# A change to a kernel

A Trainium2 kernel in raw Bass. Each change is traced through the code before it is run; then its result is given, and at the end why.

## The inputs

From the reference program:

~~~python
D_MODEL = 2048
BATCH = 1
SEQ = 256
DEPTH = 1
DEC_BATCH = 1
DEC_SEQ = 64
PAST_LEN = 256
CHUNK = 64
M_HEADS = 8
M_DK = 128
M_DV = 128
F_BIAS = 3.0
A_HEADS = 8
A_KV = 2
A_DH = 128
I_HEADS = 8
I_DH = 64
TOPK_MAX = 256
Q_BLOCK = 128
N_MEM = 256
C_HEADS = 4
C_DH = 256
N_BRANCH = 3
BRANCH_W = 1024
D_FF = 5632
CONV_W = 3
ROPE_THETA = 500000.0
ROPE_FRAC = 4
EPS = 1e-6
NEG = -1e30
IN_SPLITS = (M_HEADS * M_DK, M_HEADS * M_DK, M_HEADS * M_DV, M_HEADS * M_DV, M_HEADS, M_HEADS,
             A_HEADS * A_DH, A_KV * A_DH, A_KV * A_DH, I_HEADS * I_DH, I_DH, I_HEADS,
             C_HEADS * C_DH, N_BRANCH * D_MODEL)
IN_WIDTH = sum(IN_SPLITS)
kernel_name = "hybrid_mlstm_dsa_memxattn_convffn_step"
_drawn_inputs = setup_inputs
def setup_inputs(seed: int = 0) -> dict:
    key = jax.random.key(seed)
    ks = jax.random.split(key, 28)
    f32 = jnp.float32
    def nrm(k, shape, scale=1.0):
        return jax.random.normal(k, shape, f32) * scale
    F2 = 2 * D_FF
    return {
        "x_prompt": nrm(ks[0], (BATCH, SEQ, D_MODEL)),
        "x_sample": nrm(ks[1], (DEC_BATCH, DEC_SEQ, D_MODEL)),
        "mem_prompt": nrm(ks[2], (BATCH, N_MEM, D_MODEL)),
        "cache_dsa_k": nrm(ks[3], (DEPTH, DEC_BATCH, PAST_LEN, A_KV, A_DH)),
        "cache_dsa_v": nrm(ks[4], (DEPTH, DEC_BATCH, PAST_LEN, A_KV, A_DH)),
        "cache_dsa_kidx": nrm(ks[5], (DEPTH, DEC_BATCH, PAST_LEN, I_DH)),
        "state_mlstm_C": nrm(ks[6], (DEPTH, DEC_BATCH, M_HEADS, M_DV, M_DK), M_DK ** -0.5),
        "state_mlstm_n": nrm(ks[7], (DEPTH, DEC_BATCH, M_HEADS, M_DK), M_DK ** -0.5),
        "state_mlstm_m": nrm(ks[8], (DEPTH, DEC_BATCH, M_HEADS)),
        "state_ffn_conv": nrm(ks[9], (DEPTH, DEC_BATCH, CONV_W - 1, F2)),
        "cache_mem_k": nrm(ks[10], (DEPTH, DEC_BATCH, N_MEM, C_HEADS, C_DH)),
        "cache_mem_v": nrm(ks[11], (DEPTH, DEC_BATCH, N_MEM, C_HEADS, C_DH)),
        "g_mix": 1.0 + nrm(ks[12], (DEPTH, D_MODEL), 0.05),
        "w_in": nrm(ks[13], (DEPTH, D_MODEL, IN_WIDTH), D_MODEL ** -0.5),
        "b_igate": nrm(ks[14], (DEPTH, M_HEADS), 0.1),
        "b_fgate": F_BIAS + nrm(ks[15], (DEPTH, M_HEADS), 0.5),
        "w_branch": nrm(ks[16], (DEPTH, N_BRANCH, BRANCH_W, D_MODEL), BRANCH_W ** -0.5),
        "w_out": nrm(ks[17], (DEPTH, D_MODEL, D_MODEL), D_MODEL ** -0.5),
        "g_mem": 1.0 + nrm(ks[18], (DEPTH, D_MODEL), 0.05),
        "w_mem_kv": nrm(ks[19], (DEPTH, D_MODEL, 2 * C_HEADS * C_DH), D_MODEL ** -0.5),
        "g_ffn": 1.0 + nrm(ks[20], (DEPTH, D_MODEL), 0.05),
        "w_up": nrm(ks[21], (DEPTH, D_MODEL, F2), D_MODEL ** -0.5),
        "conv_w": nrm(ks[22], (DEPTH, CONV_W, F2), CONV_W ** -0.5),
        "conv_b": nrm(ks[23], (DEPTH, F2), 0.02),
        "w_down": nrm(ks[24], (DEPTH, D_FF, D_MODEL), D_FF ** -0.5),
        "g_final": 1.0 + nrm(ks[25], (D_MODEL,), 0.05),
    }
def setup_inputs(seed=0):
    import zlib
    import numpy as np
    out = dict(_drawn_inputs(seed))
    spreads = {}
    factors = {'conv_b': 4.487}
    for name, (base, spread) in spreads.items():
        noise = np.random.default_rng([zlib.crc32(name.encode()), seed]).standard_normal(out[name].shape)
        drawn = base * np.exp(spread * noise) if base else spread * noise
        out[name] = __import__('jax').numpy.asarray(drawn.astype(out[name].dtype))
    for name, factor in factors.items():
        out[name] = (out[name] * factor).astype(out[name].dtype)
    return out
~~~

## The kernel

This version passes the check below. Parts that the changes do not touch are left out, as marked.

~~~python
from contextlib import ExitStack, contextmanager
import numpy as np
import concourse.bass as bass
from concourse import mybir
F32 = mybir.dt.float32
F32R = mybir.dt.float32r
ACT = mybir.ActivationFunctionType
ALU = mybir.AluOpType
AX = mybir.AxisListType
ds = bass.ds
P = 128
D = 2048
TP, TS = 256, 64
T = TP + TS
PAST = 256
SS = PAST + TS
CH = 64
NCH = T // CH
KT = D // P
# ... lines 20 to 25 left out
EPS = 1e-6
# ... lines 27 to 31 left out
O_AQ = O_IF + 16
O_AK = O_AQ + 1024
O_AV = O_AK + 256
O_IQ = O_AV + 256
O_IKW = O_IQ + 512
O_CQ = O_IKW + 72
O_G = O_CQ + 1024
WIN = O_G + 3 * D
RING = 4
UK = 8
LEAD = 2
U_C, T_C = 0, 0
U_B, T_B = U_C + CHD * 12, T_C + CHD * 3
U_A, T_A = U_B + 18, T_B + 9
U_Q, T_Q = U_A + MH * 8, T_A + MH * 4
U_G, T_G = U_Q + AH * 2, T_Q + AH
U_O, T_O = U_G + KT * 9, T_G + KT * 6
U_F, T_F = U_O + KT * 2, T_O + KT
UF_G, TF_G = GT * 4 + KT * 2, GT * 2 + KT
UNITS = U_F + GROUPS * UF_G
# ... lines 52 to 57 stand in the diff
XW = X_I + CH
BRANCHES = (0, 2, 1)
KV_UNITS = [u for n in range(4) for u in (("k", 0, n), ("v", 0, 2 * n), ("k", 1, n), ("v", 0, 2 * n + 1))]
KV_UNITS += [("k", 2, n) for n in range(4)] + [("v", 1, n) for n in range(8)] + [("k", 3, n) for n in range(4)]
KV_LAST = {(kind, h): j for j, (kind, h, n) in enumerate(KV_UNITS)}
U_CQ, T_CQ = len(KV_UNITS), CHD
MEM_SUM, MEM_ROW, X_SUM, X_ROW = 12, 14, 19, 21
WARM = 24
C_SLOTS = {2: (("scores", 0),), 3: (("probs", 0),), 4: (("values", 0), ("scores", 1)), 5: (("probs", 1),),
           6: (("values", 1), ("scores", 2)), 7: (("probs", 2),), 8: (("values", 2), ("scores", 3)), 9: (("probs", 3),),
           10: (("values", 3),)}
C_V_SPLITS = {2: 0, 3: 1, 5: 2, 7: 3}
C_TURNED = (0, 2, 5, 7, 10)
I_PROMPT, I_ADDED = (0, 2, 6, 8, 12), (0, 4, 10, 14, 20)
C_ID, C_ONE, C_TRI = 0, 128, 256
C_COS128, C_SIN128, C_COS64, C_SIN64 = (384 + n * T for n in range(4))
C_ADM = 384 + 4 * T
CW = C_ADM + KEYS
C_FIRST = 384
SWAP128 = [(n + 16) % 32 for n in range(32)]
SWAP64 = [(n + 8) % 16 if n < 16 else n for n in range(32)]
SHIFT8 = [n + 8 if n < 8 else n for n in range(32)]
def shape_tables():
# ... lines 81 to 86 left out
    for d, oc, os in ((128, C_COS128, C_SIN128), (64, C_COS64, C_SIN64)):
        r, half = d // 4, d // 8
        inv = np.float32(500000.0) ** (-np.arange(half, dtype=np.float32) * np.float32(2.0) / np.float32(r))
        ang = pos[:, None] * inv.astype(np.float32)[None, :]
        for p in range(P):
            q = p % d
            c[p, oc:oc + T] = np.cos(ang[:, q % half]) if q < r else 1.0
            sign = -1.0 if q < half else 1.0
            c[p, os:os + T] = sign * np.sin(ang[:, q % half]) if q < r else 0.0
# ... lines 96 to 99 left out
class Steps:
    def __init__(self, eng, sem):
        self.eng, self.sem, self.n, self.base = eng, sem, 0, 0
    def did(self, ins):
        ins.then_inc(self.sem, 1)
        self.n += 1
    def settle(self):
        self.eng.wait_ge(self.sem, self.base + self.n)
# ... lines 108 to 137 left out
def layer(nc, a, o):
    with ExitStack() as ctx:
# ... lines 140 to 142 left out
        R_XN = R_RING + 3 * RING * UK * P * 4
        R_BC = R_XN + 2 * KT * T * 4
        R_BA = R_BC + 2 * 8 * T * 4
# ... lines 146 to 201 left out
        cqs = wc("c_q_sample", [3, 2, TS])
# ... lines 203 to 261 left out
        qs = wp("q_sample", [2, 2, TS])
# ... lines 263 to 292 left out
        fnv = wf("ffn_norm_var", [3, T])
        hg = at("h_scaled", R_BA, [KT, TP])
        hgs = at("h_scaled_sample", R_BA + KT * TP * 4, [KT, TS])
        ytok = at("y_tokens", R_XN, [3, D])
        gates = nc.dram_tensor("gate_scratch", (MH, 2, XW), F32, kind="Internal").ap()
        psum = [ctx.enter_context(nc.psum_tensor(f"bank{n}", [P, 512], F32)) for n in range(8)]
        G, M = psum[0:2], psum[2:8]
        y_banks = M[0:5] + G
# ... lines 301 to 310 left out
        act_own, dve_own = sem("act_own"), sem("dve_own")
# ... lines 312 to 316 left out
        sums, variances, roots = sem("sums"), sem("variances"), sem("roots")
# ... lines 318 to 329 left out
        i_lg, i_relu, i_acc, i_key = (sem("i_" + n) for n in ("logits", "relu", "score", "sample_keys"))
        g_0, g_f8, g_l, g_a, g_X, g_xo, g_mo = (sem("g_" + n) for n in ("zeros", "f_rows", "ln", "ig_minus_b", "rows",
                                                                         "rows_out", "m_out"))
        a_dm, a_De, a_s0, a_vn, a_sd, a_tok, a_s1, a_dn, a_hn, a_hT, a_co, a_cn, a_ga, a_hi, a_lo, a_out = (
            sem("a_" + n) for n in ("masked", "decays", "scores", "v_tokens", "decayed", "values", "states", "denominators",
                                    "h_tokens", "h_turned", "C_prompt", "C_sample", "gated", "hi", "lo", "C_out"))
        g_e = sem("g_exp_minus_m")
        a_de, a_ds = [sem(f"a_rows_in{e}") for e in range(2)], sem("a_pair_in")
        a_tri = sem("a_pair_mask")
        q_pl, q_vh, q_vl = (sem("q_" + n) for n in ("pT_lo", "v_hi", "v_lo"))
        r_own, q_sw, q_rope, q_sc, q_nm, q_exp, q_pn, q_pt, q_pT, q_pv, q_hi, q_lo = (
            sem("q_" + n) for n in ("rotating", "swapped", "roped", "scores", "negmax", "exp", "probs",
                                    "transposes", "pT", "values", "hi", "lo"))
        m_sum, m_hi, m_lo = (sem("m_" + n) for n in ("sum", "hi", "lo"))
        f_us, f_ext, f_c0, f_conv, f_th, f_y, f_hi, f_lo, f_rms = (
            sem("f_" + n) for n in ("state", "ext", "tap2", "conv", "tanh", "y", "hi", "lo", "rms"))
        h_sq, h_sum, h_hi, h_lo, h_g, h_last = (sem("h_" + n) for n in ("square", "square_sum", "hi", "lo", "scaled", "last_tile"))
        y_T, y_act, y_dve, y_out, u_out = (
            sem(n) for n in ("y_transposed", "y_tokens_act", "y_tokens_dve", "y_out", "u_out"))
        KD = (UK, GT - UK)
# ... lines 350 to 360 stand in the diff
        def kv_stored(eng):
            eng.wait_ge(c_ko, 16 * CHD)
            eng.wait_ge(c_vo, 16 * CHD)
        block = ctx.enter_context(nc.Block())
        @block.sync
        def _(sp):
            def mem_chunk(n):
                sp.dma_start(memT[:, 4 * n:4 * n + 4, :].rearrange("p k t -> p (k t)"),
                             a["memT"][:, n * 4 * NMEM:(n + 1) * 4 * NMEM]).then_inc(mem_in[n], 16)
            def x_chunk(n):
                sp.dma_start(xT[:, 4 * n:4 * n + 4, :].rearrange("p k t -> p (k t)"),
                             a["xT"][:, n * 4 * T:(n + 1) * 4 * T]).then_inc(x_in[n], 16)
            def columns():
                sp.dma_start(ccols[:, :, :].rearrange("p j f -> p (j f)"), a["conv_cols"]).then_inc(rows_in, 16)
                sp.dma_start(mcol[0:MH, :], a["m_state_col"]).then_inc(rows_in, 16)
                sp.dma_start(gbias[0:MH, :], a["if_bias"]).then_inc(rows_in, 16)
            def identity():
                sp.dma_start(K[:, 0:C_FIRST], a["tables"][:, 0:C_FIRST]).then_inc(ident_in, 16)
            def tables():
                sp.dma_start(K[:, C_FIRST:CW], a["tables"][:, C_FIRST:CW]).then_inc(tables_in, 16)
            def load(pl, j, src, n=UK):
                sp.wait_ge(w_lo, pl.free(j))
                sp.sem_inc(sp_passed, 1)
                sp.dma_start(raw[:, pl.slot(j), 0:n, :].rearrange("p k c -> p (k c)"), src).then_inc(raw_in[pl.slot(j)], 16)
# ... lines 385 to 387 left out
            sp.dma_start(raw[:, pl.slot(0), :, :].rearrange("p k c -> p (k c)"), a["w_mem"][0]).then_inc(raw_in[pl.slot(0)], 16)
# ... lines 389 to 404 left out
            with sp.Fori(1, MH) as h:
# ... lines 406 to 408 left out
            with sp.Fori(0, AH // 2) as i:
# ... lines 410 to 412 left out
            with sp.Fori(0, KT // 4) as i:
# ... lines 414 to 416 left out
                        load_unit(pl, 9 * n + j, a["w_in"], i * 24 + (4 * CHD + 18 + 8 * MH + 2 * AH + 6 * n + j))
                    for m in range(3):
                        load_unit(pl, 9 * n + 6 + m, a["w_branch"], i * 12 + (3 * n + m))
            with sp.Fori(0, KT // 2) as i:
                pl = place(U_O, T_O, i, 4, 2)
                for j in range(4):
                    load_unit(pl, j, a["w_out"], i * 4 + j)
            for g in range(GROUPS):
                with sp.Fori(0, GT) as f:
                    pl = place(U_F + g * UF_G, T_F + g * TF_G, f, 4, 2)
                    for j in range(4):
                        load_unit(pl, j, a["w_up"], f * 4 + (4 * g * GT + j))
                pl = place(U_F + g * UF_G + 4 * GT, T_F + g * TF_G + 2 * GT)
                parts = ((0, UK * P), (UK * P, GT * P))
                for part, (c0, c1) in enumerate(parts):
                    for e in range(2):
                        load(pl, 2 * part + e, a["w_down"][g * KT + e][:, c0:c1], KD[part])
                with sp.Fori(1, KT // 2) as i:
                    pl = place(U_F + g * UF_G + 4 * GT, T_F + g * TF_G + 2 * GT, i, 4, 2)
                    for e in range(2):
# ... lines 437 to 443 stand in the diff
            sp.wait_ge(b_kio, 48)
# ... lines 445 to 451 stand in the diff
            pe.sem_inc(c_pv, 2)
            def multiply(pl, t, units, n, m=P, parts=None, each=None, c0=0, between=None):
                b = pl.bank(t)
                pe.wait_ge(bank_read[b], pl.bank_free(t))
                out = G[b][0:m, c0:n]
                for un, (j, hi, lo, k0, nk) in enumerate(units):
                    if un and parts is not None:
                        pe.wait_ge(*parts)
                    if un and between is not None:
                        between()
                    pe.wait_ge(w_lo, pl.through(j))
                    for k in range(nk):
                        if each is not None:
                            pe.wait_ge(*each(k0 + k))
                        h, l = whi[:, pl.slot(j), k, 0:m], wlo[:, pl.slot(j), k, 0:m]
                        pe.matmul(out, h, hi[:, k0 + k, c0:n], start=un == 0 and k == 0, stop=False)
                        pe.matmul(out, h, lo[:, k0 + k, c0:n], start=False, stop=False)
                        last = pe.matmul(out, l, hi[:, k0 + k, c0:n], start=False,
                                         stop=un == len(units) - 1 and k == nk - 1)
                    last.then_inc(w_used, 1)
            def tile_x(pl, t, j, each=None, c0=0):
                multiply(pl, t, [(j, xhi, xlo, 0, UK), (j + 1, xhi, xlo, UK, UK)], T, each=each, c0=c0)
            def k_unit(pl, head, j, un):
                h, l = v_units(whi, pl.slot(j)), v_units(wlo, pl.slot(j))
                for k in range(4):
                    k_ = 4 * un + k
                    if j == 0:
# ... lines 479 to 481 left out
                        for e in range(2):
                            out, c = K_BANKS[head][e], slice(e * P, e * P + P)
# ... lines 484 to 486 left out
                        for e in range(2):
                            out, c = K_BANKS[head][e], slice(e * P, e * P + P)
# ... lines 489 to 492 left out
                    for e in range(2):
                        c = slice(e * P, e * P + P)
# ... lines 495 to 505 left out
            def v_unit(pl, j, un):
                h, l = (w[:, pl.slot(j), :, :].rearrange("p (k four) c -> p k (four c)", four=4) for w in (whi, wlo))
                pe.wait_ge(w_hi, pl.split(j))
                for k in range(2):
                    k_ = 2 * un + k
                    for m in range(2):
                        tok = slice(m * P, m * P + P)
# ... lines 513 to 532 left out
            def c_scores(h):
                pe.wait_ge(c_kl, h + 1)
                pe.wait_ge(c_ql, 2 * h + 2)
                for t in range(2):
                    tok, out = slice(t * P, t * P + P), M[1][:, t * NMEM:(t + 1) * NMEM]
# ... lines 538 to 554 left out
            def c_values(h):
# ... lines 556 to 561 left out
                for d in range(2):
                    b = M[3 + d]
                    c = slice(d * P, d * P + P)
# ... lines 565 to 568 left out
                    for r in (1, 0) if h % 2 else ():
                        x = T - TS * r
                        for m in range(2):
                            last = mm(b[:, x:x + TS], cv[r][:, m, c], c_pTs[:, m, TS * r:TS * r + TS], m == 0, m == 1)
# ... lines 573 to 604 left out
            for t in range(9):
                tile_x(pl, t, 2 * t, c0=CH if 1 <= t < 5 else 0)
                for name, h in C_SLOTS.get(2 * CHD + t, ()):
                    stages[name](h)
                if t == 4:
# ... lines 610 to 612 left out
                    for u in range(3):
                        n = P if u < 2 else TS
# ... lines 615 to 688 left out
            for t in range(4):
                tile_x(pl, t, 2 * t)
                if t == 0:
# ... lines 692 to 696 left out
                    for j in range(2):
                        for u in range(2):
                            turn(M[0][:, u * 256 + j * P:u * 256 + j * P + P], vraw[:, j, u * P:u * P + P])
                        last = turn(M[1][0:TS, j * P:j * P + P], vraw[:, j, TP:T])
# ... lines 701 to 747 left out
            def q_values(i):
                j = i // 2
                v = slice(j * P, j * P + P)
# ... lines 751 to 754 left out
                for u, (out, r) in enumerate(((both, slice(0, TP)), (both[:, :, P:TP], slice(TP, KEYS)))):
# ... lines 756 to 815 left out
                    for e in range(2):
                        b = pl.bank(e)
                        if part == 0:
                            pe.wait_ge(bank_read[b], pl.bank_free(e))
                        elif e == 0:
                            pe.wait_ge(f_lo, GT * (g + 1) + 1)
                        j = 2 * part + e
                        pe.wait_ge(w_lo, pl.through(j))
                        for k in range(KD[part]):
                            h, l = whi[:, pl.slot(j), k, :], wlo[:, pl.slot(j), k, :]
                            y = part * KD[0] + k
                            pe.matmul(G[b][:, 0:T], h, yhi[:, y, :], start=part == 0 and k == 0, stop=False)
                            pe.matmul(G[b][:, 0:T], h, ylo[:, y, :], start=False, stop=False)
                            last = pe.matmul(G[b][:, 0:T], l, yhi[:, y, :], start=False,
                                             stop=part == 1 and k == KD[1] - 1)
                        last.then_inc(w_used, 1)
                with pe.Fori(1, KT // 2) as i:
                    pl = place(U_F + g * UF_G + 4 * GT, T_F + g * TF_G + 2 * GT, i, 4, 2)
                    for e in range(2):
                        multiply(pl, e, [(2 * e, yhi, ylo, 0, KD[0]), (2 * e + 1, yhi, ylo, KD[0], KD[1])], T)
            pl = place(UNITS - 4, T_END - 2)
            def y_turns(n0, n1):
                for n in range(n0, n1):
# ... lines 839 to 845 stand in the diff
                        x = hg[:, 4 * q + k, u * P:u * P + P] if u < 2 else hgs[:, 8 * q + 2 * k:8 * q + 2 * k + 2, :].rearrange("p k t -> p (k t)")
                        last = pe.transpose(y_banks[n % 7][:, k * P:k * P + P], x, ident)
                    last.then_inc(y_T, 1)
            ones = K[:, C_ONE:C_ONE + 1]
            pe.wait_ge(h_sum, 2 * KT + 1)
            for u in range(3):
                mm(M[5][:, u:u + 1], hacc[:, u * P:u * P + P], ones, u == 0, False)
            for u in range(3):
                pe.wait_ge(h_sq, 2 * KT + u)
                last = mm(M[5][:, u:u + 1], h2_all[:, u * P:u * P + P], ones, False, u == 2)
            last.then_inc(sums, 1)
            y_turns(0, len(Y_BATCHES))
        @block.scalar
        def _(act):
            act.dma_start(gcols[:, :, :].rearrange("p g k -> p (g k)"), a["gain_cols"]).then_inc(gains_in, 16)
            act.sem_inc(f_us, 1)
            act.sem_inc(bank_read[0], 1)
            act.sem_inc(bank_read[1], 1)
            def split(pl, *units):
                for j in units:
                    j += LEAD
                    act.wait_ge(raw_in[pl.slot(j)], pl.loads(j))
                    act.wait_ge(w_used, pl.free(j))
                    act.copy(whi[:, pl.slot(j), :, :], raw[:, pl.slot(j), :, :]).then_inc(w_hi, 1)
# ... lines 870 to 874 left out
            def root(done, n, v):
                act.wait_ge(variances, done)
                act.activation(v[:, 1, 0:n], v[:, 0, 0:n], ACT.Sqrt).then_inc(roots, 1)
            def mem_his(n):
                for k in (2 * n, 2 * n + 1):
                    act.activation(mhi[:, k, :], memT[:, k, :], ACT.Identity, scale=gcols[:, 1, k:k + 1]).then_inc(mm_hi, 1)
# ... lines 881 to 941 left out
            def c_his(h):
                for d in range(2):
                    act.wait_ge(c_pv, h * 2 + (d + 3))
                    if h % 2:
                        act.copy(bhi[2][:, h * 2 - 2 + d, TP:T], M[3 + d][:, T:T + TS])
                    n = T if h % 2 else TP
                    act.copy(bhi[2][:, h * 2 + d, 0:n], M[3 + d][:, 0:n]).then_inc(c_hi, 1)
            def v_tokens(p):
                act.wait_ge(t_inv, 1)
                act.wait_ge(w_used, pl.through(KV_LAST["v", p]))
                for m in range(2):
                    act.activation(mv[:, 2 * p:2 * p + 2, m, :], G[m][:, :].rearrange("p (h c) -> p h c", h=2), ACT.Identity,
                                   scale=mnv[:, m:m + 1]).then_inc(bank_read[m], 1)
            def v_done(p):
                for m in range(2):
                    act.wait_ge(bank_read[m], pl.bank_read(2 * p + m))
                act.sem_inc(c_mvn, 2)
            after = {0: (lambda: mem_squares(0),), 1: (lambda: mem_chunk(1),), 2: (lambda: mem_squares(1),),
                     4: (lambda: mem_chunk(2),), 6: (lambda: mem_squares(2),), 8: (lambda: mem_chunk(3),),
                     9: (lambda: mem_squares(3),), 12: (lambda: root(1, 2, nvar),), 16: (lambda: v_tokens(0),),
                     19: (lambda: root(2, 3, nvar),)}
# ... lines 963 to 998 left out
            for t in range(9):
# ... lines 1000 to 1010 left out
                if t == 0:
                    act.wait_ge(b_if, 1)
                    act.activation(g_i[0:MH, :], ifw[0:MH, :], ACT.Identity, bias=gbias[0:MH, 0:1])
                    act.wait_ge(g_f8, 1)
                    act.activation(g_f[0:MH, :], fsh[0:MH, :], ACT.Identity, bias=gbias[0:MH, 1:2]).then_inc(act_own, 1)
# ... lines 1016 to 1048 left out
            def a_tokens_scaled(h):
                act.wait_ge(a_dn, h + 1)
                for u in range(3 if h % 2 else 2):
                    last = act.activation(hn[:, u, :], M[4][:, u * (P + 1):u * (P + 1) + P], ACT.Identity, scale=den[:, 4 + u:5 + u])
# ... lines 1053 to 1065 left out
            def a_head(i, h, e, lo, stored):
                pl = head(i, e)
                for t in range(4):
                    split(pl, 2 * t, 2 * t + 1)
                    if t == 0:
# ... lines 1071 to 1077 left out
                        else:
# ... lines 1079 to 1082 left out
                            act.copy(vns[0:TS, :], M[1][0:TS, 0:256]).then_inc(b_v, 1)
# ... lines 1084 to 1106 left out
            def q_exps(i):
                act.wait_ge(q_nm, i + 1)
                for e in range(2):
                    for u, keys in enumerate((slice(0, P), slice(P, KEYS))):
# ... lines 1111 to 1179 left out
            def last_square():
                act.wait_ge(h_sum, 2 * KT + 1)
                for u in range(3):
                    act.wait_ge(h_last, u + 1)
                    t = slice(u * P, u * P + X_ROWS[u])
                    act.activation(h2[:, t], hT[:, KT - 1, t], ACT.Square).then_inc(h_sq, 1)
            for k0, k1, done in ((0, 2, hT_in), (2, KT, hT_rest)):
                act.dma_start(hT[:, k0:k1, :].rearrange("p k t -> p (k t)"), a["xT"][:, k0 * T:k1 * T]).then_inc(done, 16)
            with act.Fori(0, KT // 2) as i:
                pl = place(U_O, T_O, i, 4, 2)
                for e in range(2):
                    split(pl, 2 * e, 2 * e + 1)
                    square(pl, e, i * 2 + e, i * 2 + (e + 1))
                    act.activation(xhi[:, i * 2 + e, :], hT[:, i * 2 + e, :], ACT.Identity,
                                   scale=gcols[:, 2, ds(i * 2 + e, 1)]).then_inc(h_hi, 1)
            def conv_inputs(pl, e, pair, col):
# ... lines 1196 to 1198 left out
                act.activation(cbuf[:, e, 0:T + 2], ext[:, e, 2:E2], ACT.Identity, scale=ccols[:, 2, ds(col, 1)],
# ... lines 1200 to 1205 left out
            def up(g, f, first):
# ... lines 1207 to 1211 left out
                elif g == 0:
                    root(3, T, fnv)
# ... lines 1214 to 1218 left out
            def h_tail(pl, e, k, last=False):
# ... lines 1220 to 1223 left out
                act.activation(hg[:, k, :], hT[:, k, 0:TP], ACT.Identity, scale=gcols[:, 3, ds(k, 1)])
                act.activation(hgs[:, k, :], hT[:, k, TP:T], ACT.Identity, scale=gcols[:, 3, ds(k, 1)]).then_inc(h_g, 1)
            for g in range(GROUPS):
                up(g, 0, True)
                with act.Fori(1, GT) as f:
                    up(g, f, False)
                y_part(GT - 1, g * GT + (GT - 1))
                u0, t0 = U_F + g * UF_G + 4 * GT, T_F + g * TF_G + 2 * GT
                if g < GROUPS - 1:
                    with act.Fori(0, KT // 2) as i:
                        split(place(u0, t0, i, 4, 2), 0, 1, 2, 3)
            pl = place(u0, t0)
            split(pl, 0, 1, 2, 3)
            h_tail(pl, 0, 0)
            with act.Fori(1, KT // 2 - 1) as i:
                pl = place(u0, t0, i, 4, 2)
                split(pl, 0, 1)
                h_tail(place(u0 - 4, t0 - 2, i, 4, 2), 1, i * 2 - 1)
                split(pl, 2, 3)
                h_tail(pl, 0, i * 2)
            pl = place(UNITS - 4, T_END - 2)
            split(pl, 0, 1)
            h_tail(place(UNITS - 8, T_END - 4), 1, KT - 3)
            act.activation(fnv[:, 1, 8:9], fnv[:, 2, 8:9], ACT.Sqrt)
# ... lines 1248 to 1262 stand in the diff
            dve.memset(zeros[:, :, :].bitcast(F32), 0.0).then_inc(t_zero, 1)
            dve.sem_inc(w_lo, RING)
            dve.sem_inc(c_lo, 2)
            for s_ in (m_sum, m_lo, f_y, f_lo):
                dve.sem_inc(s_, 1)
            f32 = lambda ap: ap.bitcast(F32)
            def split(pl, *units):
                for j in units:
                    j += LEAD
                    dve.wait_ge(w_hi, pl.split(j))
                    dve.tensor_tensor(wlo[:, pl.slot(j), :, :], raw[:, pl.slot(j), :, :],
                                      f32(whi[:, pl.slot(j), :, :]), ALU.subtract).then_inc(w_lo, 1)
            def read_tile(pl, t, j, out, m=P, n=T):
                dve.wait_ge(w_used, pl.through(j))
                b = pl.bank(t)
                dve.tensor_copy(out, G[b][0:m, 0:n]).then_inc(bank_read[b], 1)
            def lo_part(out, x, hi, done):
                dve.tensor_tensor(out, x, f32(hi), ALU.subtract).then_inc(done, 1)
            def rms(which, n, total, v):
                dve.tensor_scalar(v[:, 0, 0:n], total, 1.0 / D, EPS, ALU.mult, ALU.add).then_inc(variances, 1)
                dve.wait_ge(roots, which + 1)
                own.did(dve.reciprocal(v[:, 2, 0:n], v[:, 1, 0:n]))
                own.settle()
                own.did(dve.scalar_tensor_tensor(v[:, 1, 0:n], v[:, 2, 0:n], -0.5, v[:, 2, 0:n], ALU.mult, ALU.mult))
                own.settle()
                own.did(dve.tensor_tensor(v[:, 1, 0:n], v[:, 1, 0:n], v[:, 0, 0:n], ALU.mult))
                own.settle()
                own.did(dve.scalar_tensor_tensor(v[:, 2, 0:n], v[:, 1, 0:n], 1.5, v[:, 2, 0:n], ALU.add, ALU.mult))
# ... lines 1291 to 1295 left out
            def square_part(n):
                dve.wait_ge(t_sq, n + 1)
                x = sq[:, n % 2, :, :].rearrange("p k t -> p (k t)")
                own.did(dve.tensor_tensor(x[:, 0:512], x[:, 0:512], x[:, 512:1024], ALU.add))
                own.settle()
                dve.tensor_tensor(sq_part[:, n, 0:NMEM], x[:, 0:NMEM], x[:, NMEM:512], ALU.add).then_inc(t_red, 1)
            def square_sum():
                dve.wait_ge(t_red, 4)
                own.did(dve.tensor_tensor(sq_part[:, 0:2, 0:NMEM], sq_part[:, 0:2, 0:NMEM], sq_part[:, 2:4, 0:NMEM], ALU.add))
                own.settle()
                dve.tensor_tensor(sq_sum[:, 0, 0:NMEM], sq_part[:, 0, 0:NMEM], sq_part[:, 1, 0:NMEM], ALU.add).then_inc(t_sum, 1)
            def inverse_columns(n, widths):
                cols = len(widths)
                dve.wait_ge(t_tot, n + 1)
                rms(n, cols, M[n][:, 0:cols], nvar)
                own.settle()
# ... lines 1312 to 1321 left out
            def inverse_row(n, out, width):
                dve.wait_ge(t_row, n + 1)
                own.did(dve.tensor_copy(out[:, :], M[n][:, 0:width]))
                own.settle()
                if n == 0:
                    dve.sem_inc(t_minv, 1)
            def k_features(h):
# ... lines 1329 to 1337 left out
                own.settle()
                for e in range(2):
                    own.did(dve.tensor_tensor(kf[:, h, e, :], kf[:, h, e, :], K_BANKS[h][e][:, 0:NMEM], ALU.add))
                own.settle()
# ... lines 1342 to 1356 left out
            for n in range(2):
                dve.wait_ge(w_hi if n else hi_first, 1)
                u = slice(4 * n, 4 * n + 4)
# ... lines 1360 to 1365 left out
            def c_softmax(h):
# ... lines 1367 to 1372 left out
                own.settle()
                dve.tensor_scalar(c_st[:, 1, 0:n], c_st[:, 0, 0:n], -1.0 / 16, None, ALU.mult).then_inc(c_nm, 1)
                dve.wait_ge(c_exp, h + 1)
                own.did(dve.reciprocal(c_st[:, 3, 0:n], c_st[:, 2, 0:n]))
                own.settle()
# ... lines 1378 to 1394 left out
            def c_q_lo(n):
# ... lines 1396 to 1402 left out
                dve.sem_inc(bank_read[b], 1)
            def c_los(h):
                for d in range(2):
                    dve.wait_ge(c_hi, h * 2 + (d + 1))
                    if h % 2:
                        k = h * 2 - 2 + d
                        dve.tensor_tensor(blo[2][:, k, TP:T], M[3 + d][:, T:T + TS], f32(bhi[2][:, k, TP:T]), ALU.subtract)
                    n = T if h % 2 else TP
                    lo_part(blo[2][:, h * 2 + d, 0:n], M[3 + d][:, 0:n], bhi[2][:, h * 2 + d, 0:n], c_lo)
            after = {0: (lambda: square_part(0),), 1: (lambda: mem_los(2), lambda: mem_los(3)), 2: (lambda: square_part(1),),
# ... lines 1413 to 1416 left out
                     19: (lambda: inverse_columns(1, (P, P, TS)),), 20: (lambda: k_features(2),),
# ... lines 1418 to 1437 left out
            def m_rows():
# ... lines 1439 to 1441 left out
                own.settle()
                own.did(dve.tensor_tensor_scan(mrow[0:MH, 0:TP], lf[0:MH, 0:TP], g_i[0:MH, 0:TP], 0.0, ALU.add, ALU.max))
                own.did(dve.tensor_tensor_scan(mrow[0:MH, TP:T], lf[0:MH, TP:T], g_i[0:MH, TP:T], mcol[0:MH, 0:1],
                                               ALU.add, ALU.max))
            parts = ((0, X_0, 0, TP), (1, X_0 + CH, CH, TP), (0, X_2, P, TP), (1, X_2 + CH, P + CH, TP), (0, X_4, TP, T))
            def b_rows():
                for half, x, t0, t1 in parts:
                    own.did(dve.tensor_tensor_scan(xr[0:MH, half, x:x + t1 - t0], lf[0:MH, t0:t1], zrow[0:MH, t0:t1],
                                                   0.0, ALU.add, ALU.add))
                own.settle()
            def a_rows():
                for half, x, t0, t1 in parts:
                    last = dve.tensor_tensor(arow[0:MH, t0:t0 + CH], g_i[0:MH, t0:t0 + CH], xr[0:MH, half, x:x + CH],
                                             ALU.subtract)
                own.did(last)
                dve.sem_inc(dve_passed, 1)
                own.settle()
                own.did(dve.tensor_copy(mrow[0:MH, T:T + CH], mrow[0:MH, TP:T]))
                own.did(dve.tensor_copy(arow[0:MH, T:T + CH], arow[0:MH, TP:T]))
                own.settle()
                dve.sem_inc(g_a, 1)
                for half in range(2):
                    own.did(dve.scalar_tensor_tensor(xr[0:MH, half, X_I:XW], xr[0:MH, 0, X_4:X_E], mcol[0:MH, 0:1],
                                                     mrow[0:MH, TP:T], ALU.add, ALU.subtract))
                own.settle()
            def x_rows():
                for half, x, t0, t1 in parts:
                    y = xr[0:MH, half, x:x + t1 - t0]
                    last = dve.tensor_tensor(y, y, mrow[0:MH, t0:t1], ALU.subtract)
                last.then_inc(g_X, 1)
            score = [msk[0:P, 0:P], msk[0:P, P:KEYS], msk[0:TS, KEYS:KEYS + SS]]
            both = msk[:, KEYS:KEYS + SS]
            def accs(n):
                for e in range(2):
                    h = 2 * n + e
                    dve.wait_ge(i_relu, I_PROMPT[n] + e + 1)
                    for u, keys in enumerate((slice(0, P), slice(P, KEYS))):
# ... lines 1479 to 1481 left out
                        else:
                            dve.wait_ge(i_acc, I_ADDED[n] + u + 1 if e else I_ADDED[n - 1] + u + 3)
                            dve.scalar_tensor_tensor(score[u], rlp[:, e, keys], w, score[u],
                                                     ALU.mult, ALU.add).then_inc(i_acc, 1)
                for e in range(2) if n % 2 else ():
# ... lines 1487 to 1491 left out
                    else:
                        dve.wait_ge(i_acc, I_ADDED[n] + 5 if e else I_ADDED[1] + 6)
                        dve.scalar_tensor_tensor(both, rls[:, e, :], w, both, ALU.mult, ALU.add).then_inc(i_acc, 1)
# ... lines 1495 to 1501 left out
            for t in range(9):
                split(pl, 2 * t, 2 * t + 1)
                b = pl.bank(t)
                if t == 0:
# ... lines 1506 to 1509 left out
                    own.settle()
                    dve.sem_inc(bank_read[b], 1)
                    dve.sem_inc(b_if, 1)
# ... lines 1513 to 1528 left out
                if t == 5:
# ... lines 1530 to 1532 left out
                    own.did(dve.tensor_scalar(iw[0:TS, 2, :], M[2][0:TS, 80:88], IH ** -0.5, None, ALU.mult))
                    own.did(dve.tensor_scalar(iw[TS:P, 2, 0:6], M[2][0:TS, 82:88], IH ** -0.5, None, ALU.mult))
                    own.settle()
                    dve.sem_inc(b_iw, 1)
# ... lines 1537 to 1553 left out
            def select(*us):
                for u in us:
                    own.did(dve.max(top8[0:P if u < 2 else TS, u, :], score[u]))
                own.settle()
                dve.sem_inc(dve_passed, 1)
                for u in us:
                    own.did(dve.match_replace(score[u], top8[0:P if u < 2 else TS, u, :], score[u], TAKEN))
                own.settle()
            def a_mask(i, e):
                tri = K[:, C_TRI:C_TRI + P]
                dve.wait_ge(a_de[e], i * 32 + 32)
                dve.tensor_tensor(DE[:, e, 0:P], DE[:, e, 0:P], tri, ALU.add)
                last = dve.tensor_tensor(DE[:, e, X_2:X_4], DE[:, e, X_2:X_4], tri, ALU.add)
                if e:
                    dve.wait_ge(a_pad, 1)
                    dve.wait_ge(a_ds, 96 * (i + 1))
                    last = dve.tensor_tensor(DEs[:, :], DEs[:, :], tri2[:, :], ALU.add)
                last.then_inc(a_dm, 1)
            def a_decay(h, e):
# ... lines 1573 to 1578 left out
                if e:
                    dve.tensor_tensor(SD[:, KEYS:KEYS + P], M[2][:, KEYS:KEYS + P], DEs[:, :], ALU.mult)
                    q = a_sample(h // 2, 0)
                    for n in range(2):
                        r = slice(n * CH, n * CH + CH)
# ... lines 1584 to 1586 left out
            def a_combine(h, e, stored):
# ... lines 1588 to 1592 left out
                own.settle()
                own.did(dve.tensor_tensor(den[:, 0:n], den[:, 0:n], d, ALU.max))
                own.settle()
                dve.reciprocal(den[:, 4:4 + n], den[:, 0:n]).then_inc(a_dn, 1)
                if e:
# ... lines 1598 to 1601 left out
                    for n in range(2):
                        last = dve.scalar_tensor_tensor(co[:, 1 + n, 0:P + 1], cs[:, n, 0:P + 1], DEi[:, n, CH - 1:CH],
                                                        M[3][:, (n + 1) * (P + 1):(n + 2) * (P + 1)], ALU.mult, ALU.add)
                    last.then_inc(a_cn, 1)
            def a_gated(h, e):
                dve.wait_ge(a_hT, h + 1)
                last = dve.scalar_tensor_tensor(ga[:, 0:TP], a_prompt(e, 3), 1.0, M[5][:, 0:TP], ALU.add, ALU.mult)
                if e:
                    last = dve.scalar_tensor_tensor(ga[:, TP:TP + P], a_sample(h // 2, 3), 1.0, M[5][:, TP:KEYS], ALU.add, ALU.mult)
# ... lines 1611 to 1642 left out
            own.did(dve.tensor_copy(rls[0:TS, 0, :], msk[TS:P, KEYS:KEYS + SS]))
            own.settle()
            own.did(dve.tensor_tensor(score[2], score[2], rls[0:TS, 0, :], ALU.add))
            own.did(dve.tensor_tensor(msk[:, 0:KEYS], msk[:, 0:KEYS], K[:, C_ADM:C_ADM + KEYS], ALU.add))
            own.settle()
# ... lines 1648 to 1660 left out
            own.settle()
# ... lines 1662 to 1664 left out
            own.settle()
            def q_masked(i):
                dve.wait_ge(q_sc, i + 1)
                for e in range(2):
                    dve.scalar_tensor_tensor(pp[:, e, :], M[e][:, 0:KEYS], P ** -0.5, msk[:, 0:KEYS], ALU.mult, ALU.add)
                own.did(dve.scalar_tensor_tensor(ps[:, 0:SS], M[2][:, 0:SS], P ** -0.5, msk[:, KEYS:KEYS + SS], ALU.mult, ALU.add))
                own.settle()
# ... lines 1672 to 1674 left out
                own.settle()
# ... lines 1676 to 1680 left out
            def q_probs(i):
                dve.wait_ge(q_exp, i + 1)
                own.did(dve.reciprocal(q_st[:, 0, :], q_st[:, 2, :]))
                own.settle()
                for e in range(2):
                    for u, keys in enumerate((slice(0, P), slice(P, KEYS))):
# ... lines 1687 to 1719 left out
            def merge_tiles(i, stages):
                pl = place(U_G, T_G, i, 36, 24)
                for n in range(4):
# ... lines 1723 to 1727 left out
                    for m, b in enumerate(BRANCHES):
# ... lines 1729 to 1736 left out
                        dve.scalar_tensor_tensor(gtmp[:, :] if m else acc[:, :], th[:, b, :], 1.0, G[bank][:, 0:T],
                                                 ALU.add, ALU.mult).then_inc(bank_read[bank], 1)
                        dve.wait_ge(bank_read[bank], pl.bank_read(t))
                        if m:
                            add = dve.tensor_tensor(acc[:, :], acc[:, :], gtmp[:, :], ALU.add)
                            if m == 1:
                                own.did(add)
                                own.settle()
                            else:
                                add.then_inc(m_sum, 1)
# ... lines 1747 to 1754 left out
            def add_h(pl, e, k, j=None):
                dve.wait_ge(w_used, pl.through(2 * e + 1 if j is None else j))
                b = pl.bank(e)
                dve.tensor_tensor(hT[:, k, :], hT[:, k, :], G[b][:, 0:T], ALU.add).then_inc(bank_read[b], 1)
            def add_square(squared, summed):
                dve.wait_ge(h_sq, squared)
                dve.wait_ge(h_sum, summed)
                dve.tensor_tensor(hacc[:, 0:T], hacc[:, 0:T], h2, ALU.add).then_inc(h_sum, 1)
# ... lines 1763 to 1782 left out
            def taps(e, pair, col, pl):
# ... lines 1784 to 1786 left out
                dve.tensor_tensor(ext[:, e, 2:2 + TP], G[b][:, 0:TP], fnv[:, 2, 0:TP], ALU.mult)
                dve.tensor_tensor(ext[:, e, TP + 4:E2], G[b][:, TP:T], fnv[:, 2, TP:T], ALU.mult).then_inc(bank_read[b], 1)
# ... lines 1789 to 1791 left out
                own.did(dve.scalar_tensor_tensor(c, ext[:, e, 1:T + 3], ccols[:, 1, ds(col, 1)], c, ALU.mult, ALU.add))
                own.settle()
                dve.scalar_tensor_tensor(c, ext[:, e, 0:T + 2], ccols[:, 0, ds(col, 1)], c, ALU.mult, ALU.add)\
                   .then_inc(f_conv, 1)
            def silu(pair):
                dve.wait_ge(f_th, pair + 1)
                own.did(dve.scalar_tensor_tensor(gth[:, 0:T + 2], gth[:, 0:T + 2], 1.0, cbuf[:, 0, 0:T + 2],
                                                 ALU.add, ALU.mult))
# ... lines 1800 to 1807 left out
            def up(g, f, first):
# ... lines 1809 to 1813 left out
                elif g == 0:
                    dve.wait_ge(sums, 1)
                    rms(2, T, M[0][:, 0:T], fnv)
                    own.settle()
# ... lines 1818 to 1838 left out
            dve.wait_ge(variances, 3)
# ... lines 1840 to 1845 left out
            add_h(pl, 1, 1, 3)
            add_square(KT + 1, KT + 2)
            with dve.Fori(1, KT // 2 - 1) as i:
                pl = place(u0, t0, i, 4, 2)
                split(pl, 0, 1)
                add_square(i * 2 + KT, i * 2 + (KT + 1))
                add_h(pl, 0, i * 2)
                split(pl, 2, 3)
                add_square(i * 2 + (KT + 1), i * 2 + (KT + 2))
                add_h(pl, 1, i * 2 + 1)
            pl = place(UNITS - 4, T_END - 2)
            split(pl, 0, 1)
            add_square(2 * KT - 2, 2 * KT - 1)
            add_h(pl, 0, KT - 2)
            add_square(2 * KT - 1, 2 * KT)
            dve.wait_ge(w_used, pl.through(3))
            b = pl.bank(1)
            for u in range(3):
                t = slice(u * P, u * P + X_ROWS[u])
                dve.tensor_tensor(hT[:, KT - 1, t], hT[:, KT - 1, t], G[b][:, t], ALU.add).then_inc(h_last, 1)
# ... lines 1866 to 1883 stand in the diff
                pool.wait_ge(s_, value)
                pool.sem_inc(pool_passed, 1)
            def k_load(h):
                if h >= 2:
                    pool.wait_ge(c_sc, 2)
                pool.dma_start(ckT[:, h % 2, :, :].rearrange("p d m -> p (d m)"), a["cache_mem_kT"][h]).then_inc(c_ck, 16)
            def v_load(h):
                if h >= 2:
                    pool.wait_ge(c_pv, 6)
                pool.dma_start(cv[h % 2][:, :, :].rearrange("p m c -> p (m c)"), a["cache_mem_v"][h]).then_inc(c_cv, 16)
            def k_store(h):
                pool.wait_ge(c_kf, h + 1)
                pool.dma_start(o["p_mem_k"][h], kf[:, h, :, :].rearrange("p d m -> p (d m)")).then_inc(c_ko, 16)
            def v_store(h):
                pool.wait_ge(c_mvn, h + 1)
                pool.dma_start(o["p_mem_v"][h], mv[:, h, :, :].rearrange("p m c -> p (m c)")).then_inc(c_vo, 16)
            def x_square_part(c):
                pool.wait_ge(t_sq, c + 5)
                x = sq[:, c % 2, :, :].rearrange("p k t -> p (k t)")
                pool.tensor_tensor(x[:, 0:2 * T], x[:, 0:2 * T], x[:, 2 * T:4 * T], ALU.add).then_inc(p_own, 1)
# ... lines 1904 to 1906 left out
                pool.tensor_tensor(sq_part[:, c % 2, :], x[:, 0:T], x[:, T:2 * T], ALU.add).then_inc(x_red, 1)
                pool.wait_ge(x_red, c + 1)
                if c:
                    out = sq_sum[:, 1, :] if c == 3 else sq_part[:, c % 2, :]
                    pool.tensor_tensor(out, sq_part[:, 0, :], sq_part[:, 1, :], ALU.add).then_inc(x_sum if c == 3 else p_own, 1)
                else:
                    pool.sem_inc(p_own, 1)
# ... lines 1914 to 1947 left out
            def rope(n, swapped, parts, cos, sin, done):
# ... lines 1949 to 1954 left out
                for x, lo, hi in parts:
                    last = pool.tensor_tensor(x, x, swapped[:, lo:hi], ALU.add)
# ... lines 1957 to 1975 left out
            def a_load(h, e):
                for half in range(2):
                    pool.dma_start(DE[half * 64:half * 64 + 64, e, :],
                                   gates[ds(h, 1), half, 0:KEYS].broadcast_to([64, KEYS])).then_inc(a_de[e], 16)
            def pair_load(h):
                for e in range(2):
                    r = slice(e * CH, e * CH + CH)
# ... lines 1983 to 2010 left out
            store(o["p_v"][0, 0].rearrange("t j d -> t (j d)"), o["s_v"][0, 0].rearrange("t j d -> t (j d)"),
                  vnp[:, :, :], vns[0:TS, :], b_vo)
# ... lines 2013 to 2032 left out
OUTS = {"y_prompt": (1, TP, D), "y_sample": (P, D // 2), "p_k": (P, 2, TP), "p_v": (1, 1, TP, 2, 128), "kidx": (64, T),
        "p_C": (MH, P, P + 1), "p_m": (1, 1, MH), "conv": (P, 8 * FT),
        "p_mem_k": (CHD, P, 2 * NMEM), "p_mem_v": (CHD, P, 2 * 256), "s_k": (P, 2, TS), "s_v": (1, 1, TS, 2, 128),
# ... lines 2036 to 2042 left out
def lay_out(x):
    w_in = x["w_in"][0]
    small_tile = np.zeros((D, P), np.float32)
# ... lines 2046 to 2048 left out
    wide = np.concatenate([w_in, small_tile], axis=1)
# ... lines 2050 to 2053 left out
    starts += [O_G + b * D + n * P for n in range(KT) for b in range(3)]
# ... lines 2055 to 2059 left out
    return {
        "w_mem": np.stack([row_tiles(w_mem[n * 256:n * 256 + 256, 1024 + h * 512:1536 + h * 512] if kind == "v" else
                                     w_mem[n * 512:n * 512 + 512, h * 256:h * 256 + 256]) for kind, h, n in KV_UNITS]),
        "w_in": column_tiles(wide, starts),
        "w_branch": np.stack([row_tiles(w_br[b][:, n * P:n * P + P]) for n in range(KT) for b in BRANCHES]),
        "w_out": column_tiles(x["w_out"][0], range(0, D, P)),
# ... lines 2066 to 2078 left out
def returned(r):
# ... lines 2080 to 2085 left out
    y_sample = r["y_sample"].reshape(2, TS, KT // 2, P).transpose(1, 2, 0, 3).reshape(1, TS, D)
    return (r["y_prompt"], y_sample, k["p_k"], r["p_v"], ki[None, None, 0:TP], c["p_C"], r["p_C"][None, None, :, :, P], r["p_m"], p_conv,
            mem_k, mem_v, k["s_k"], r["s_v"], ki[None, None, TP:T], c["s_C"], r["s_C"][None, None, :, :, P], r["s_m"], s_conv)
def kernel(**inputs):
# ... lines 2090 to 2100 left out
    return tuple(np.ascontiguousarray(x) for x in returned({n: r.results[0][f"out_{n}"] for n in OUTS}))
~~~

## The check

Each version is built for the chip and then run in the instruction-level simulator with its race detector on. The run must end, and the outputs must be finite and agree with the reference within bounds. A version can fail by a data race, a semaphore race, a deadlock, NaN or inf, wrong values, a read of memory that it has not written, or a refusal by the build. The simulator fills memory that was never written with NaN and refuses most reads of bytes that still belong to an earlier tile.

## Change 1, to the kernel above

~~~diff
--- before.py
+++ after.py
@@ -52,6 +52,7 @@
 T_END = T_F + GROUPS * TF_G
 X_ROWS = (P, P, TS)
 KEYS = P + TP
+Y_STORES = ((0, 0, 1), (0, 1, 1), (1, 0, 2), (2, 0, 4), (0, 2, 2), (1, 2, 2))
 Y_BATCHES = ((0, 0), (0, 1), (1, 0), (1, 1), (2, 0), (2, 1), (0, 2), (0, 3), (1, 2), (1, 3))
 X_0, X_2, X_4, X_E = 0, TP, KEYS, KEYS + CH
 X_I = X_E
@@ -350,11 +351,11 @@
         def v_units(w, slot):
             return w[:, slot, :, :].rearrange("p (k two) c -> p k (two c)", two=2)
         def y_store(eng, n):
-            u, half = Y_BATCHES[2 * n][0], Y_BATCHES[2 * n][1] // 2
+            u, q, wide = Y_STORES[n]
             eng.wait_ge(y_act, n + 1)
             eng.wait_ge(y_dve, n + 1)
             if u < 2:
-                c = slice(half * (D // 2), (half + 1) * (D // 2))
+                c = slice(q * (D // 4), (q + wide) * (D // 4))
                 eng.dma_start(o["y_prompt"][0].rearrange("(u p) n -> u p n", p=P)[u][:, c], ytok[:, u, c]).then_inc(y_out, 16)
             else:
                 eng.dma_start(o["y_sample"], ytok[:, 2, 0:D // 2]).then_inc(y_out, 16)
@@ -437,7 +438,7 @@
                         for part, (c0, c1) in enumerate(parts):
                             w = a["w_down"][ds(i * 2 + (g * KT + e), 1)].rearrange("o p c -> (o p) c")
                             load(pl, 2 * e + part, w[:, c0:c1], KD[part])
-            for n in (0, 1, 2, 4):
+            for n in (0, 1, 2, 3, 5):
                 y_store(sp, n)
             kv_stored(sp)
             sp.wait_ge(b_vo, 32)
@@ -445,7 +446,7 @@
             sp.wait_ge(g_mo, 32)
             sp.wait_ge(a_out, 32 * MH)
             sp.wait_ge(u_out, 16)
-            sp.wait_ge(y_out, 80)
+            sp.wait_ge(y_out, 96)
         @block.tensor
         def _(pe):
             pe.sem_inc(w_used, RING)
@@ -839,7 +840,9 @@
                     u, q = Y_BATCHES[n]
                     pe.wait_ge(h_g, 8 * q + 8 if u == 2 else 4 * q + 4)
                     if n >= 7:
-                        pe.wait_ge(y_dve if (n - 7) % 2 else y_act, (n - 7) // 2 + 1)
+                        pe.wait_ge(y_act, n - 6)
+                        if n < 9:
+                            pe.wait_ge(y_dve, n - 6)
                     elif n >= 5:
                         pe.wait_ge(bank_read[n - 5], pl.bank_read((n - 5 - pl.bank(0)) % 2))
                     for k in range(4):
@@ -1248,15 +1251,13 @@
             for e in range(2):
                 h_tail(pl, e, KT - 2 + e, e == 1)
             root(4, 3, fnv)
-            act.wait_ge(f_rms, 2)
-            for n in range(0, len(Y_BATCHES), 2):
+            for n, c0, c1 in ((0, 0, 256), (1, 0, 256)) + tuple((n, 0, 512) for n in range(2, len(Y_BATCHES), 2)):
                 u, q = Y_BATCHES[n]
                 act.wait_ge(y_T, n + 1)
-                if u == 2:
-                    act.wait_ge(f_rms, 3)
-                act.activation(ytok[:, u, q * 4 * P:(q + 1) * 4 * P], y_banks[n % 7][:, :], ACT.Identity,
+                act.wait_ge(f_rms, u + 1)
+                act.activation(ytok[:, u, q * 4 * P + c0:q * 4 * P + c1], y_banks[n % 7][:, c0:c1], ACT.Identity,
                                scale=fnv[:, 2, u:u + 1]).then_inc(y_act, 1)
-            y_store(act, 3)
+            y_store(act, 4)
         @block.vector
         def _(dve):
             own = Steps(dve, dve_own)
@@ -1866,18 +1867,32 @@
             dve.wait_ge(h_last, 3)
             dve.sem_inc(bank_read[b], 1)
             dve.wait_ge(sums, 2)
-            rms(3, 3, M[5][:, 0:3], fnv)
-            dve.wait_ge(dve_own, own.n)
-            dve.sem_inc(f_rms, 2)
-            for n in range(1, len(Y_BATCHES), 2):
+            var, half, root, step, r = fnv[:, 0, 0:3], fnv[:, 0, 16:19], fnv[:, 1, 0:3], fnv[:, 1, 16:19], fnv[:, 2, 16:19]
+            dve.tensor_scalar(var, M[5][:, 0:3], 1.0 / D, EPS, ALU.mult, ALU.add).then_inc(variances, 1)
+            dve.wait_ge(variances, 4)
+            own.did(dve.tensor_scalar(half, var, -0.5, None, ALU.mult))
+            dve.wait_ge(roots, 4)
+            own.did(dve.reciprocal(r, root))
+            own.settle()
+            own.did(dve.tensor_scalar(step[:, 0:1], r[:, 0:1], half[:, 0:1], r[:, 0:1], ALU.mult, ALU.mult))
+            own.did(dve.tensor_tensor(step[:, 1:3], r[:, 1:3], half[:, 1:3], ALU.mult))
+            own.settle()
+            dve.tensor_scalar(fnv[:, 2, 0:1], step[:, 0:1], 1.5, r[:, 0:1], ALU.add, ALU.mult).then_inc(f_rms, 1)
+            def scaled(n, c0, c1):
                 u, q = Y_BATCHES[n]
                 dve.wait_ge(y_T, n + 1)
-                if u == 2:
-                    dve.wait_ge(f_rms, 3)
-                dve.tensor_scalar(ytok[:, u, q * 4 * P:(q + 1) * 4 * P], y_banks[n % 7][:, :],
+                dve.wait_ge(f_rms, u + 1)
+                dve.tensor_scalar(ytok[:, u, q * 4 * P + c0:q * 4 * P + c1], y_banks[n % 7][:, c0:c1],
                                   fnv[:, 2, u:u + 1], None, ALU.mult).then_inc(y_dve, 1)
-                if n == 1:
-                    dve.tensor_copy(fnv[TS:P, 2, 2:3], fnv[0:TS, 2, 2:3]).then_inc(f_rms, 1)
+            scaled(0, 256, 512)
+            own.did(dve.tensor_tensor(step[:, 1:3], step[:, 1:3], r[:, 1:3], ALU.mult))
+            own.settle()
+            dve.scalar_tensor_tensor(fnv[:, 2, 1:3], step[:, 1:3], 1.5, r[:, 1:3], ALU.add, ALU.mult).then_inc(f_rms, 1)
+            scaled(1, 256, 512)
+            dve.wait_ge(f_rms, 2)
+            dve.tensor_copy(fnv[TS:P, 2, 2:3], fnv[0:TS, 2, 2:3]).then_inc(f_rms, 1)
+            for n in range(3, len(Y_BATCHES), 2):
+                scaled(n, 0, 512)
         @block.gpsimd
         def _(pool):
             def wait(s_, value):
~~~

### Trace

Step 1, inventory.
- `Y_STORES`: six (u, q, wide) triples. `y_store` reads them; its waits stay `y_act >= n+1`, `y_dve >= n+1`.
- sync: stores 0, 1, 2, 3, 5; final `y_out` 96.
- tensor: new slot waits for transpose batches 7, 8, 9.
- scalar: batches 0 and 1 only columns 0:256, then 2, 4, 6, 8 whole; waits `f_rms >= u+1`; stores 4.
- vector: `rms(3, ...)` unrolled over `fnv` columns 0:3 and 16:19; `f_rms` rises 1, 2, 3; `scaled` takes columns 256:512 of batches 0 and 1, then 3, 5, 7, 9.

Step 2, store coverage. The `y_act` ticks are 1: batch 0 left, 2: batch 1 left, 3: batch 2, 4: batch 4, 5: batch 6, 6: batch 8. The `y_dve` ticks are 1: batch 0 right, 2: batch 1 right, 3: batch 3, 4: batch 5, 5: batch 7, 6: batch 9. Store 0 takes u=0 columns 0:512 after 1/1. Store 1 takes 512:1024 after 2/2. Store 2 takes u=1 0:1024, batches 2 and 3, after 3/3. Store 3 is the sample, batches 4 and 5, after 4/4. Store 4 takes u=0 1024:2048, batches 6 and 7, after 5/5. Store 5 takes u=1 1024:2048, batches 8 and 9, after 6/6. Each column is written before it is stored. Six stores of 16 make 96, which equals the final wait.

Step 3, bank reuse by TensorE. `y_banks` has seven entries, `M[0:5]` and `G`. Batch 7 reuses bank index 0, held by batch 0: `y_act >= 1` and `y_dve >= 1` cover both halves. Batch 8 reuses index 1: both at 2. Batch 9 reuses index 2, batch 2, read by ScalarE alone: `y_act >= 3`, and skipping `y_dve` at n=9 loses nothing. Batches 5 and 6 keep their `bank_read` waits. `M[5]`, with the sums, is not in `y_banks`. No cycle appears: batches 0 to 6 wait on no `y_act` or `y_dve`.

Step 4, the scale arithmetic. `var` is written and increments `variances`; `dve.wait_ge(variances, 4)` precedes `half`. ScalarE's `root(4, 3, fnv)` reads row 0 columns 0:3 and makes `roots` 4, which VectorE awaits before `reciprocal(r, root)`. `own.settle()` then covers `half` and `r`. Column 0: step = r·half·r = -0.5·var·r², then (step+1.5)·r, the formula of `rms`. Columns 1:3: r·half, later multiplied by r, settled, then (step+1.5)·r. Same values.

Step 5, does a same-engine dependency lack a wait? Both `step` writes are followed by `own.settle()` before the column 0 result. The second product on `step[:, 1:3]` comes after that settle and has its own settle before `scalar_tensor_tensor`. The result at `fnv[:, 2, 2]` is awaited by `dve.wait_ge(f_rms, 2)` before the copy to partitions 64:128. Closed. The base of `own` after the loops is unprinted; the removed `rms` used the same `settle` at this point.

Step 6, does scratch 16:19 meet another engine's access? ScalarE's warm-up touches `fnv[:, 1, 8:9]` and `fnv[:, 2, 8:9]`, and `root(4, 3, fnv)` touches columns 0:3. The earlier full-width root is ordered by `roots` 3. `taps` read row 2 on VectorE long before, and `sums` 2 lies between. No overlap.

Step 7, `f_rms` values. Only VectorE's printed lines increment it, 1, 2, 3 in turn. ScalarE's batch 0 and 1 need 1; batches 2, 6, 8 need 2; batch 4 needs 3. VectorE's batch 3 needs 2 and batch 5 needs 3. While the copy writes column 2, ScalarE may read column 1 for batch 2: different bytes. Each wait has one set of increments that can meet it.

Step 8, operands. `tensor_scalar` with two [P, 1] scalars of one dtype is legal, as is an immediate with a pointer scalar. All `fnv` operands start at partition 0 save the retained copy, which has one input. The PSUM input of `scaled` is a single one. Whether an omitted line of the vector function uses an outer `half` or `step` is not printed.

Step 9, who reads bank `M[0]` and when? ScalarE:
`act.wait_ge(y_T, n + 1)`, `act.wait_ge(f_rms, u + 1)`, then reads `y_banks[0][:, 0:256]`.
VectorE:
`dve.wait_ge(y_T, n + 1)`, `dve.wait_ge(f_rms, u + 1)`, then reads `y_banks[0][:, 256:512]`.
Both need `y_T >= 1` and `f_rms >= 1` and nothing from each other. The bytes are disjoint, 0:1024 and 1024:2048 of one 2 KiB bank, but the partitions are the same 128. The Trainium skill, under PSUM bank collisions, says that two different engines on one bank and 32-partition quadrant at once raise `PSUM_COLLISION`, ScalarE-read against VectorE-read and disjoint columns included, with wrong data for readers. It asks for guards by bank and quadrant, not address.

Step 10, does timing or a later semaphore separate them? The column 0 result's `f_rms` increment releases both engines; `y_T` 1 is likewise common. With both satisfied, each starts a 256-column read of bank 0. `y_act` and `y_dve` are awaited only by TensorE and the stores, after the reads. No line orders the pair.

Step 11, batch 1 repeats it on `M[1]`. VectorE first does the column 1:3 steps, ScalarE goes straight on; a `y_T` 2 that arrives late would release both together, and nothing orders them on any schedule. The removed code gave each batch, hence each bank, to a single engine: even to ScalarE, odd to VectorE. Batches 2 to 9 still do. Batch 7 on `M[0]` and batch 8 on `M[1]` wait for both readers.

Step 12, weighing. Stores, counts, bank recycling, scale values and scratch columns hold. What remains is the unordered ScalarE and VectorE read pair on bank 0, met at the first output batch, then on bank 1. Both are reads of disjoint bytes, so a detector that compares bytes alone would let them through and the values would be right. Under the bank rule they conflict. The expected failure is a PSUM bank conflict at batch 0, with real doubt about whether read against read is reported.

Verdict before the run: it fails with a data race (chance of passing: 42 in 100).

### Result

The version failed with a data race.

~~~text
PsumBankConflict: PSUM bank conflict (core 0): Activation READ(bank2) and the earlier DVE READ(bank2) both use PSUM bank 2, partitions 0-31, and nothing orders them: the earlier instruction is DVE instruction #1901 and engine Activation is only synchronized with DVE instructions through #1900.
Prior Instruction I-15934 : DVE TensorScalarPtr wait:S[f_rms]>=1 out=[dt.float32@y_tokens_167_set+256:[[6144, 128], [1, 256]]] in=[dt.float32@bank2_set+256:[[512, 128], [1, 256]], dt.float32@ffn_norm_var_164_set+640:[[960, 128], [1, 1]]] op0=AluOpType.mult reverse0=False op1=AluOpType.bypass reverse1=False apply_transpose=False is_tensor_scalar_addr=False is_scalar_tensor_tensor=False is_tensor_tensor_scan=False negate_second_output=False  update:S[y_tokens_dve]++1
Current Instruction I-13223 : ACT Activation wait:S[f_rms]>=1 out=[dt.float32@y_tokens_167_set:[[6144, 128], [1, 256]]] in=[dt.float32@bank2_set:[[512, 128], [1, 256]], 0, dt.float32@ffn_norm_var_164_set+640:[[960, 128], [1, 1]], 0] func=ActivationFunctionType.Identity  update:S[y_tokens_act]++1
~~~

## Trying a fix

Steps 9 to 11 found it: `bank2` is `M[0]`, Activation I-13223 reads columns 0:256, DVE I-15934 columns 256:512. A repair must keep each bank with one reading engine; collecting left halves in `y_banks[0]` and right halves in `y_banks[1]` preserves the halves, whereas ordering the readers would serialise them.

~~~diff
--- before.py
+++ after.py
@@ -841,12 +841,11 @@
                     pe.wait_ge(h_g, 8 * q + 8 if u == 2 else 4 * q + 4)
                     if n >= 7:
-                        pe.wait_ge(y_act, n - 6)
-                        if n < 9:
-                            pe.wait_ge(y_dve, n - 6)
+                        pe.wait_ge(y_dve if n == 8 else y_act, max(n - 6, 2))
                     elif n >= 5:
                         pe.wait_ge(bank_read[n - 5], pl.bank_read((n - 5 - pl.bank(0)) % 2))
                     for k in range(4):
                         x = hg[:, 4 * q + k, u * P:u * P + P] if u < 2 else hgs[:, 8 * q + 2 * k:8 * q + 2 * k + 2, :].rearrange("p k t -> p (k t)")
-                        last = pe.transpose(y_banks[n % 7][:, k * P:k * P + P], x, ident)
+                        b, c = (k // 2, n * 256 + k % 2 * P) if n < 2 else (n % 7, k * P)
+                        last = pe.transpose(y_banks[b][:, c:c + P], x, ident)
                     last.then_inc(y_T, 1)
             ones = K[:, C_ONE:C_ONE + 1]
@@ -1254,7 +1253,8 @@
             for n, c0, c1 in ((0, 0, 256), (1, 0, 256)) + tuple((n, 0, 512) for n in range(2, len(Y_BATCHES), 2)):
                 u, q = Y_BATCHES[n]
-                act.wait_ge(y_T, n + 1)
+                b, s = (0, n * 256) if n < 2 else (n % 7, 0)
+                act.wait_ge(y_T, max(n + 1, 2))
                 act.wait_ge(f_rms, u + 1)
-                act.activation(ytok[:, u, q * 4 * P + c0:q * 4 * P + c1], y_banks[n % 7][:, c0:c1], ACT.Identity,
+                act.activation(ytok[:, u, q * 4 * P + c0:q * 4 * P + c1], y_banks[b][:, s:s + c1 - c0], ACT.Identity,
                                scale=fnv[:, 2, u:u + 1]).then_inc(y_act, 1)
             y_store(act, 4)
@@ -1881,7 +1881,8 @@
             def scaled(n, c0, c1):
                 u, q = Y_BATCHES[n]
-                dve.wait_ge(y_T, n + 1)
+                b, s = (1, n * 256) if n < 2 else (n % 7, 0)
+                dve.wait_ge(y_T, max(n + 1, 2))
                 dve.wait_ge(f_rms, u + 1)
-                dve.tensor_scalar(ytok[:, u, q * 4 * P + c0:q * 4 * P + c1], y_banks[n % 7][:, c0:c1],
+                dve.tensor_scalar(ytok[:, u, q * 4 * P + c0:q * 4 * P + c1], y_banks[b][:, s:s + c1 - c0],
                                   fnv[:, 2, u:u + 1], None, ALU.mult).then_inc(y_dve, 1)
             scaled(0, 256, 512)
~~~

ScalarE alone reads the left halves in `y_banks[0]`, VectorE alone the right halves in `y_banks[1]`. Both wait for `y_T` 2, since batch 1 now writes both banks. Batch 7 waits for `y_act` 2, batch 8 for `y_dve` 2 and batch 9 for `y_act` 3, so no reader is overtaken. Store counts are unchanged. The remaining risk is an access to the `fnv` scratch columns in a left-out line that the first fault hid. Chance of passing: 87 in 100.

The patched version passed the check.

The run confirms that one reading engine per bank for batches 0 and 1 removes the conflict; the patched version was not run on a chip. The patch cures the fault, but both engines now await batch 1's transposes before reading batch 0. "A repair must keep each bank with one reading engine" is too strong: ordered readers also suffice, and batches 7 and 8 still change each bank's reader. No run tested the slot waits alone.

## Why change 1 failed

The deciding rule, from the message and the Trainium skill's PSUM page, is that two engines on one bank and quadrant need an order, even for two reads of disjoint columns. The page says colliding readers mostly get wrong data, so on a chip the outputs could be wrong if the reads overlap in time. Before the change each batch had one reader, and TensorE's `y_act` or `y_dve` wait ordered a bank's next use behind it.

The trace in hindsight. The verdict before the run was right, at the batch named. Step 9 decided it; steps 10 and 12 hold with it.

Step 7 is false in "batches 2, 6, 8 need 2": batch 6 is `(0, 2)`, so u=0 and it needs `f_rms` >= 1; only batches 2 and 8 need 2.

Step 11 is false in "hence each bank, to a single engine": in the removed code `M[0]` served ScalarE's batch 0 and later VectorE's batch 7, ordered through TensorE's `y_act` wait.

The result settles step 12's doubt: the checker reports read against read on disjoint columns. Step 11's second pair on `M[1]` was not reached by the failing run and is absent from the patched version. Steps 5 and 8 left unprinted vector lines open; the patched version keeps that scale code and passed.

To carry over. When a change divides the evacuation of one PSUM tile between ScalarE and VectorE by columns, check that a semaphore orders the two reads or that each half has its own bank; disjoint columns of one bank and quadrant do not separate them.
